# A change to a kernel

A Trainium2 kernel in Tile. Each change is traced through the code before it is run; then its result is given, and at the end why.

## The inputs

From the reference program:

~~~python
D_MODEL = 1024
BATCH = 1
SEQ = 512
DEPTH = 1
CHUNK = 64
POOL_WINDOWS = (2, 4, 8, 16)
N_POOL_GROUPS = len(POOL_WINDOWS)
POOL_WIDTH = D_MODEL // 2
POOL_GROUP_DIM = POOL_WIDTH // N_POOL_GROUPS
SSM_HEAD_DIM = 64
SSM_WIDTH = 3 * D_MODEL // 2
SSM_HEADS = SSM_WIDTH // SSM_HEAD_DIM
SSM_GROUPS = 4
SSM_STATE = 128
CONV_WIDTH = 4
MIX_WIDTH = POOL_WIDTH + SSM_WIDTH
CONV_CHANNELS = SSM_WIDTH + 2 * SSM_GROUPS * SSM_STATE
IN_PROJ_WIDTH = POOL_WIDTH + SSM_WIDTH + CONV_CHANNELS + SSM_HEADS
D_FF = 2816
FFN_RES_WEIGHT = 0.5
N_SUBLAYERS = 3
NORM_EPS = 1e-5
kernel_name = "hybrid_pool_ssd_macaron_adaln_block"
_first_inputs = setup_inputs
~~~

The reference program's inputs, by name, type and shape:

~~~text
x: float32 [1, 512, 1024]
c: float32 [1, 1024]
w_ada: float32 [1, 1024, 9216]
b_ada: float32 [1, 9216]
norm_g: float32 [1, 3, 1024]
ffn1_in: float32 [1, 1024, 5632]
ffn1_out: float32 [1, 2816, 1024]
w_in: float32 [1, 1024, 4632]
w_pool: float32 [1, 4, 128, 128]
pool_scale: float32 [1, 512]
conv_w: float32 [1, 4, 2560]
conv_b: float32 [1, 2560]
dt_bias: float32 [1, 24]
a_log: float32 [1, 24]
d_skip: float32 [1, 24]
ssm_norm_g: float32 [1, 1536]
w_out: float32 [1, 2048, 1024]
ffn2_in: float32 [1, 1024, 5632]
ffn2_out: float32 [1, 2816, 1024]
final_g: float32 [1024]
~~~

## The kernel

This version passes the check below.

~~~python
from contextlib import ExitStack
import numpy as np
import concourse.bass as bass
import concourse.tile as tile
from concourse import mybir
F32 = mybir.dt.float32
F32R = mybir.dt.float32r
I32 = mybir.dt.int32
AF = mybir.ActivationFunctionType
ALU = mybir.AluOpType
PSUM = bass.MemoryType.PSUM
P = 128
NT = 512
HT = 256
KD = 8
NPAIR = 22
PORTIONS = ((0, 8), (8, 16), (16, 22))
NHEAD = 24
NG = 4
NCHK = 4
EPS = 1e-5
NSTART = 3
RING = 6
RAW = 3
NBIG = 44
NTMP = 8
FULL = (0, NT)
HALVES = ((0, HT), (HT, NT))
C_C = 0
C_BADA = 8
C_NG = C_BADA + 72
C_FG = C_NG + 24
C_CW = C_FG + 8
C_CB = C_CW + 80
C_PS = C_CB + 20
C_SG = C_PS + 4
C_DS = C_SG + 12
C_DTB = C_DS + 12
C_AL = C_DTB + NHEAD
C_ID = C_AL + NHEAD
NVEC = C_ID + P
K_TRI = 0
K_MASK = 128
K_CNT = 640
K_SEL = 656
NCONST = K_SEL + NHEAD
class Weights:
    def __init__(self, nc, pool, units):
        self.nc, self.pool, self.units = nc, pool, units
        self.tiles = []
        self.used = 0
    def ensure(self, upto):
        nc = self.nc
        while len(self.tiles) < min(upto, len(self.units)):
            _, ap, n = self.units[len(self.tiles)]
            raw = self.pool.tile([P, 1024], F32, name="w_raw", tag="w_raw", bufs=RAW)
            lo = self.pool.tile([P, 1024], F32R, name="w_lo", tag="w_lo", bufs=RING)
            hi = self.pool.tile([P, 1024], F32R, name="w_hi", tag="w_hi", bufs=RING)
            nc.sync.dma_start(out=raw[:, :n], in_=ap)
            nc.scalar.copy(out=hi[:, :n], in_=raw[:, :n])
            nc.vector.tensor_tensor(out=lo[:, :n], in0=raw[:, :n], in1=hi[:, :n].bitcast(F32), op=ALU.subtract)
            self.tiles.append((hi, lo))
    def take(self, keys, ahead=RING):
        i = self.used
        self.ensure(max(i + len(keys), i + ahead))
        for j, key in enumerate(keys):
            assert self.units[i + j][0] == key, (self.units[i + j][0], key)
        self.used = i + len(keys)
        out = self.tiles[i:i + len(keys)]
        for j in range(i, i + len(keys)):
            self.tiles[j] = None
        return out
class Block:
    def __init__(self, ctx, tc, a):
        self.tc, self.nc, self.a = tc, tc.nc, a
        self.sb = ctx.enter_context(tc.tile_pool(name="sb", bufs=1))
        self.ps = ctx.enter_context(tc.tile_pool(name="ps", bufs=1, space=PSUM))
        self.W = Weights(self.nc, self.sb, self.plan())
        self.pending = None
    def big(self, dt=F32):
        return self.sb.tile([P, NT], dt, name="big", tag="big", bufs=NBIG)
    def tmp(self, dt=F32):
        return self.sb.tile([P, NT], dt, name="tmp", tag="tmp", bufs=NTMP)
    def bank(self, tag="mm"):
        return self.ps.tile([P, NT], F32, name="ps_" + tag, tag=tag, bufs={"mm": 4, "t": 2, "y": 2}[tag])
    def plan(self):
        a = self.a
        u = [(("s", k), a["w1s"][k], NSTART * 256) for k in range(KD)]
        def ffn(f, first):
            for pi, (p0, p1) in enumerate(PORTIONS):
                for j in range(max(p0, first), p1):
                    for ab in range(2):
                        u.append((("in", f, j, ab), a["ffn%d_in" % f][2 * j + ab], 1024))
                for m in range(KD):
                    u.append((("out", f, pi, m), a["ffn%d_out" % f][m, :, p0 * P:p1 * P], (p1 - p0) * P))
        def mix(t):
            u.append((("mix", t), a["w_in"][t], 1024))
        ffn(1, NSTART)
        for t in range(4):
            mix(t)
        u.append((("dt",), a["w_dt"], KD * NHEAD))
        for step in self.mixer_steps():
            if step[0] in ("conv", "z"):
                for t in self.mix_tiles(*step):
                    mix(t)
            elif step[0] == "out":
                k0, k1 = step[1], step[2]
                for m in range(KD):
                    u.append((("mo", k0, m), a["w_out"][m, :, k0 * P:k1 * P], (k1 - k0) * P))
        ffn(2, 0)
        return u
    @staticmethod
    def mixer_steps():
        return (("conv", 0), ("z", 0), ("ssd", 0), ("conv", 1), ("z", 1), ("out", 0, 7), ("ssd", 1),
                ("conv", 2), ("z", 2), ("ssd", 2), ("conv", 3), ("z", 3), ("ssd", 3), ("out", 7, 13), ("out", 13, 16))
    @staticmethod
    def mix_tiles(kind, g):
        if kind == "z":
            return [4 + 3 * g + i for i in range(3)]
        return [28 + g, 32 + g] + [16 + 3 * g + i for i in range(3)]
    def mm3(self, ps, w, wc, act, sl, first, last, mcols=P):
        hi, lo = w
        ahi, alo = act
        n = sl[1] - sl[0]
        s = slice(*sl)
        c = slice(wc * mcols, (wc + 1) * mcols)
        o = ps[0:mcols, 0:n]
        T = self.nc.tensor
        T.matmul(o, lhsT=hi[:, c], rhs=ahi[:, s], start=first, stop=False)
        T.matmul(o, lhsT=hi[:, c], rhs=alo[:, s], start=False, stop=False)
        T.matmul(o, lhsT=lo[:, c], rhs=ahi[:, s], start=False, stop=last)
    def split(self, src, hi, lo, sl=FULL):
        s = slice(*sl)
        n = sl[1] - sl[0]
        self.nc.scalar.copy(out=hi[:, s], in_=src[:, :n])
        self.nc.vector.tensor_tensor(out=lo[:, s], in0=src[:, :n], in1=hi[:, s].bitcast(F32), op=ALU.subtract)
    def inv_root(self, v, y, t, u):
        V = self.nc.vector
        V.tensor_scalar(out=y.bitcast(I32), in0=v.bitcast(I32), scalar1=-0.5, scalar2=float(0x5F3759DF),
                        op0=ALU.mult, op1=ALU.add)
        V.tensor_tensor(out=t, in0=y, in1=y, op=ALU.mult)
        V.tensor_tensor(out=t, in0=t, in1=v, op=ALU.mult)
        V.tensor_scalar(out=u, in0=t, scalar1=0.375, scalar2=-1.25, op0=ALU.mult, op1=ALU.add)
        V.tensor_tensor(out=u, in0=u, in1=t, op=ALU.mult)
        V.scalar_tensor_tensor(out=y, in0=u, scalar=1.875, in1=y, op0=ALU.add, op1=ALU.mult)
        V.tensor_tensor(out=t, in0=y, in1=y, op=ALU.mult)
        V.scalar_tensor_tensor(out=t, in0=t, scalar=-0.5, in1=v, op0=ALU.mult, op1=ALU.mult)
        V.scalar_tensor_tensor(out=y, in0=t, scalar=1.5, in1=y, op0=ALU.add, op1=ALU.mult)
    def rstd(self, acc, sl, count):
        nc = self.nc
        n = sl[1] - sl[0]
        ps = self.bank("t")
        nc.tensor.matmul(ps[:, :n], lhsT=self.ones, rhs=acc[:, sl[0]:sl[1]], start=True, stop=True)
        v, y, t, u = (self.tmp()[:, :n] for _ in range(4))
        nc.vector.tensor_scalar(out=v, in0=ps[:, :n], scalar1=1.0 / count, scalar2=EPS, op0=ALU.mult, op1=ALU.add)
        self.inv_root(v, y, t, u)
        return y
    def rstd_first(self, accs):
        nc = self.nc
        ps = self.bank("t")
        for c in range(NCHK):
            for i, acc in enumerate(accs):
                nc.tensor.matmul(ps[:, 2 * c:2 * c + 2], lhsT=acc[:, c * P:(c + 1) * P], rhs=self.ones[:, 0:2],
                                 start=i == 0, stop=i == len(accs) - 1)
        v, y, t, u = (self.sb.tile([P, 2 * NCHK], F32, name="root%d" % i) for i in range(4))
        nc.vector.tensor_scalar(out=v, in0=ps[:, 0:2 * NCHK], scalar1=1.0 / (KD * P), scalar2=EPS,
                                op0=ALU.mult, op1=ALU.add)
        self.inv_root(v, y, t, u)
        pb = self.bank("y")
        for c in range(NCHK):
            d = self.tmp()
            nc.vector.tensor_scalar(out=d[:, 0:P], in0=self.ident, scalar1=y[:, 2 * c:2 * c + 1], scalar2=None,
                                    op0=ALU.mult)
            nc.tensor.matmul(pb[:, c * P:(c + 1) * P], lhsT=self.ones, rhs=d[:, 0:P], start=True, stop=True)
        rs = self.big()
        nc.scalar.copy(out=rs, in_=pb)
        return rs
    def square_into(self, src, sl, acc, first):
        s = slice(*sl)
        if first:
            self.nc.scalar.activation(out=acc[:, s], in_=src, func=AF.Square)
            return
        q = self.tmp()[:, :sl[1] - sl[0]]
        self.nc.scalar.activation(out=q, in_=src, func=AF.Square)
        self.nc.vector.tensor_tensor(out=acc[:, s], in0=acc[:, s], in1=q, op=ALU.add)
    def ada_load(self, k):
        ws = []
        for q in range(4):
            w = self.big()
            self.nc.sync.dma_start(out=w, in_=self.a["ada0"][k, q])
            ws.append(w)
        self.W.ensure(k + 1)
        return ws
    def ada_first(self, k, ws):
        nc = self.nc
        pa = self.bank("t")
        for d in range(KD):
            o = 32 * (d % 4)
            nc.tensor.matmul(pa[o:o + 32, 0:HT], lhsT=self.sc32[:, d, :],
                             rhs=ws[d // 2][:, (d % 2) * HT:(d % 2 + 1) * HT], start=d < 4, stop=d >= 4)
        row = self.tmp()
        nc.scalar.copy(out=row[:, :HT], in_=pa[:, :HT])
        return row
    def ada_turn(self, k, row):
        nc = self.nc
        pt = self.bank("t")
        for j in range(2):
            nc.tensor.transpose(out=pt[:, j * P:(j + 1) * P], in_=row[:, j * P:(j + 1) * P], identity=self.ident)
        nc.vector.tensor_reduce(out=self.mod[:, 0:2, k],
                                in_=pt[:, :HT].rearrange("p (j q r) -> p j q r", j=2, r=32)[:, :, :, 0],
                                axis=mybir.AxisListType.X, op=ALU.add)
        nc.vector.tensor_tensor(out=self.mod[:, 0:2, k], in0=self.mod[:, 0:2, k], in1=self.bada[:, 0:2, k], op=ALU.add)
        nc.vector.scalar_tensor_tensor(out=self.gs[:, 0, k:k + 1], in0=self.mod[:, 1, k:k + 1], scalar=1.0,
                                       in1=self.ng[:, 0, k:k + 1], op0=ALU.add, op1=ALU.mult)
    def ada_rest(self):
        nc, V = self.nc, self.nc.vector
        for j in (2, 4, 3, 5, 7, 6, 8):
            row = None
            for h in range(2):
                acc = self.big()
                for q in range(KD):
                    w = self.big()
                    nc.sync.dma_start(out=w, in_=self.a["ada"][j - 2, h, q])
                    s = self.sc[:, q:q + 1]
                    if q == 0:
                        V.tensor_scalar(out=acc, in0=w, scalar1=s, scalar2=None, op0=ALU.mult)
                    else:
                        V.scalar_tensor_tensor(out=acc, in0=w, scalar=s, in1=acc, op0=ALU.mult, op1=ALU.add)
                    if q < KD - 1:
                        yield
                ps = self.bank("t")
                for i in range(4):
                    nc.tensor.matmul(ps[32 * i:32 * (i + 1), 0:P], lhsT=self.ones[:, 0:32],
                                     rhs=acc[:, i * P:(i + 1) * P], start=True, stop=True)
                row = self.tmp()
                nc.scalar.copy(out=row[:, 0:P], in_=ps[:, 0:P])
                for i in range(4):
                    o = 64 * h + 16 * i
                    nc.gpsimd.dma_start(out=self.mod[o:o + 16, j, :],
                                        in_=row[32 * i:32 * i + 1, 0:P].rearrange("o (p k) -> o p k", k=KD))
                if h == 0:
                    yield
            m = self.mod[:, j, :]
            V.tensor_tensor(out=m, in0=m, in1=self.bada[:, j, :], op=ALU.add)
            sub, typ = divmod(j, 3)
            if typ == 1:
                V.scalar_tensor_tensor(out=self.gs[:, sub, :], in0=m, scalar=1.0, in1=self.ng[:, sub, :],
                                       op0=ALU.add, op1=ALU.mult)
            elif typ == 2 and sub != 1:
                V.tensor_scalar(out=m, in0=m, scalar1=0.5, scalar2=None, op0=ALU.mult)
            yield
    def pump(self, n):
        for _ in range(n):
            next(self.bg, None)
    def modulate(self, sub, k, sl, rs, h, t=None):
        nc = self.nc
        n = sl[1] - sl[0]
        if t is None:
            t = self.tmp()[:, :n]
            nc.vector.tensor_tensor(out=t, in0=self.x[:, k, sl[0]:sl[1]], in1=rs, op=ALU.mult)
        h32 = self.tmp()[:, :n]
        nc.scalar.activation(out=h32, in_=t, func=AF.Identity, scale=self.gs[:, sub, k:k + 1],
                             bias=self.mod[:, 3 * sub, k:k + 1])
        self.split(h32, h[k][0], h[k][1], sl)
    def new_h(self):
        return [(self.big(F32R), self.big(F32R)) for _ in range(KD)]
    def norm_h(self, sub, halves=HALVES):
        h = self.new_h()
        with self.tc.high_priority():
            for sl in halves:
                rs = self.rstd(self.sacc, sl, KD * P)
                for k in range(KD):
                    self.modulate(sub, k, sl, rs, h)
        return h
    def add_out(self, ps, m, sl, gate, stats):
        n = sl[1] - sl[0]
        xs = self.x[:, m, sl[0]:sl[1]]
        self.nc.vector.scalar_tensor_tensor(out=xs, in0=ps[:, :n], scalar=self.mod[:, gate, m:m + 1], in1=xs,
                                            op0=ALU.mult, op1=ALU.add)
        if stats:
            self.square_into(xs, sl, self.sacc, m == 0)
    def out_proj(self, keys, acts, gate, last, late):
        nk = len(acts)
        full = KD - late if last else KD
        for m in range(full):
            (w,) = self.W.take(keys[m:m + 1])
            ps = self.bank()
            for k in range(nk):
                self.mm3(ps, w, k, acts[k], FULL, k == 0, k == nk - 1)
            self.add_out(ps, m, FULL, gate, last)
            self.pump(3)
        if full == KD:
            return
        ws = self.W.take(keys[full:])
        for sl in HALVES:
            for m in range(full, KD):
                ps = self.bank()
                for k in range(nk):
                    self.mm3(ps, ws[m - full], k, acts[k], sl, k == 0, k == nk - 1)
                self.add_out(ps, m, sl, gate, True)
    def glu(self, pa, pb, sl, g):
        nc = self.nc
        n = sl[1] - sl[0]
        sa = self.tmp()[:, :n]
        nc.scalar.activation(out=sa, in_=pa[:, :n], func=AF.Silu)
        g32 = self.tmp()[:, :n]
        nc.vector.tensor_tensor(out=g32, in0=sa, in1=pb[:, :n], op=ALU.mult)
        self.split(g32, g[0], g[1], sl)
    def new_act(self):
        return self.big(F32R), self.big(F32R)
    def pair(self, f, j, h, g):
        wa, wb = self.W.take([("in", f, j, 0), ("in", f, j, 1)])
        pa, pb = self.bank(), self.bank()
        for ps, w in ((pa, wa), (pb, wb)):
            for k in range(KD):
                self.mm3(ps, w, k, h[k], FULL, k == 0, k == KD - 1)
        self.glu(pa, pb, FULL, g)
    def pairs_by_halves(self, f, js, h, gs):
        ws = self.W.take([("in", f, j, ab) for j in js for ab in range(2)])
        for sl in HALVES:
            pss = [self.bank() for _ in ws]
            for k in range(KD):
                for ps, w in zip(pss, ws):
                    self.mm3(ps, w, k, h[k], sl, k == 0, k == KD - 1)
            for i, g in enumerate(gs):
                self.glu(pss[2 * i], pss[2 * i + 1], sl, g)
    def ffn(self, f, h, gate, first, pumps):
        for pi, (p0, p1) in enumerate(PORTIONS):
            gs = {j: self.new_act() for j in range(p0, p1)} if pi else self.g0
            j = p0 if pi else first
            while j < p1:
                if f == 2 and j == 0:
                    self.pairs_by_halves(f, (0, 1), h, (gs[0], gs[1]))
                    j = 2
                    continue
                self.pair(f, j, h, gs[j])
                self.pump(pumps + (pi == 0))
                j += 1
            last = pi == len(PORTIONS) - 1
            self.out_proj([("out", f, pi, m) for m in range(KD)], [gs[j] for j in range(p0, p1)], gate, last, 4)
    def start(self):
        nc, sb, a = self.nc, self.sb, self.a
        V, S = nc.vector, nc.scalar
        vec = sb.tile([P, NVEC], F32, name="vec")
        cst = sb.tile([P, NCONST], F32, name="cst")
        self.wpool = sb.tile([P, NT], F32, name="wpool")
        self.x = sb.tile([P, KD, NT], F32, name="x")
        for k in range(KD):
            nc.sync.dma_start(out=self.x[:, k, :], in_=a["x"][:, k, :])
            if k == 2:
                nc.sync.dma_start(out=vec, in_=a["vec"])
        self.cst = cst
        self.vec = vec
        self.bada = vec[:, C_BADA:C_BADA + 72].rearrange("p (j k) -> p j k", k=KD)
        self.ng = vec[:, C_NG:C_NG + 24].rearrange("p (j k) -> p j k", k=KD)
        self.ident = vec[:, C_ID:C_ID + P]
        self.tri = cst[:, K_TRI:K_TRI + P]
        ones = sb.tile([P, P], F32, name="ones")
        V.memset(ones, 1.0)
        self.ones = ones
        self.sc = sb.tile([P, KD], F32, name="sc")
        S.activation(out=self.sc, in_=vec[:, C_C:C_C + KD], func=AF.Silu)
        self.sc32 = sb.tile([P, KD, 32], F32, name="sc32")
        V.tensor_copy(out=self.sc32, in_=self.sc.broadcast_to([P, KD, 32]))
        self.mod = sb.tile([P, 9, KD], F32, name="mod")
        self.gs = sb.tile([P, 3, KD], F32, name="gs")
        self.sacc = sb.tile([P, NT], F32, name="sacc")
        warm = self.bank("y")
        for i in range(20):
            nc.tensor.matmul(warm[:, 0:P], lhsT=ones, rhs=ones, start=True, stop=True)
        accs = [self.sacc] + [self.big() for _ in range(2)]
        for k in range(KD):
            self.square_into(self.x[:, k, :], FULL, accs[max(0, k - 5)], k == 0 or k > 5)
        with self.tc.high_priority():
            rs = self.rstd_first(accs)
        h = self.new_h()
        pss = [self.bank() for _ in range(4)] + [self.bank("y") for _ in range(2)]
        rows, ts = {}, {}
        def load(k):
            if k < KD:
                rows[k] = self.ada_first(k, self.ada_load(k))
            else:
                self.W.ensure(k + 1)
        def scaled(k):
            ts[k] = self.tmp()
            V.tensor_tensor(out=ts[k], in0=self.x[:, k, :], in1=rs, op=ALU.mult)
        load(0)
        scaled(0)
        load(1)
        self.ada_turn(0, rows[0])
        self.modulate(0, 0, FULL, rs, h, ts[0])
        scaled(1)
        load(2)
        self.ada_turn(1, rows[1])
        self.modulate(0, 1, FULL, rs, h, ts[1])
        for k in range(KD):
            (w,) = self.W.take([("s", k)], ahead=1)
            for i in range(2 * NSTART):
                self.mm3(pss[i], w, i, h[k], FULL, k == 0, k == KD - 1)
                if i == 2 and k + 2 < KD:
                    scaled(k + 2)
                    self.ada_turn(k + 2, rows[k + 2])
                    self.modulate(0, k + 2, FULL, rs, h, ts[k + 2])
            load(k + 3)
        self.g0 = {j: self.new_act() for j in range(*PORTIONS[0])}
        for j in range(NSTART):
            self.glu(pss[2 * j], pss[2 * j + 1], FULL, self.g0[j])
        nc.sync.dma_start(out=cst, in_=a["cst"])
        nc.sync.dma_start(out=self.wpool, in_=a["w_pool"])
        self.bg = self.ada_rest()
        return h
    def mix_tile(self, t, h):
        (w,) = self.W.take([("mix", t)])
        ps = self.bank()
        for k in range(KD):
            self.mm3(ps, w, k, h[k], FULL, k == 0, k == KD - 1)
        return ps
    def pool_in(self, h):
        nc = self.nc
        ws = self.W.take([("mix", t) for t in range(4)])
        us = [self.big() for _ in range(4)]
        for sl in HALVES:
            pss = [self.bank() for _ in ws]
            for k in range(KD):
                for ps, w in zip(pss, ws):
                    self.mm3(ps, w, k, h[k], sl, k == 0, k == KD - 1)
            for ps, u in zip(pss, us):
                nc.scalar.copy(out=u[:, sl[0]:sl[1]], in_=ps[:, :HT])
        return us
    def pool_mix(self, us, acts):
        nc, V = self.nc, self.nc.vector
        for i, u in enumerate(us):
            win = 2 << i
            s, step = u, 1
            while step < win:
                d = self.tmp()
                V.tensor_tensor(out=d[:, step:], in0=s[:, step:], in1=s[:, :NT - step], op=ALU.add)
                V.tensor_copy(out=d[:, :step], in_=s[:, :step])
                s, step = d, 2 * step
            d = self.tmp()
            e = win - 1
            V.scalar_tensor_tensor(out=d[:, e:], in0=s[:, e:], scalar=1.0 / win, in1=u[:, e:],
                                   op0=ALU.mult, op1=ALU.subtract)
            V.tensor_tensor(out=d[:, :e], in0=s[:, :e], in1=self.cst[:, K_CNT:K_CNT + e], op=ALU.mult)
            V.tensor_tensor(out=d[:, :e], in0=d[:, :e], in1=u[:, :e], op=ALU.subtract)
            ps = self.bank("t")
            nc.tensor.matmul(ps, lhsT=self.wpool[:, i * P:(i + 1) * P], rhs=d, start=True, stop=True)
            m = self.tmp()
            nc.scalar.activation(out=m, in_=ps, func=AF.Identity, scale=self.vec[:, C_PS + i:C_PS + i + 1])
            self.split(m, *acts[i])
    def dt_all(self, h):
        nc, V, S, T = self.nc, self.nc.vector, self.nc.scalar, self.nc.tensor
        sb = self.sb
        (w,) = self.W.take([("dt",)])
        ps = self.bank()
        for k in range(KD):
            self.mm3(ps, w, k, h[k], FULL, k == 0, k == KD - 1, mcols=NHEAD)
        raw = self.tmp()
        S.copy(out=raw[0:NHEAD, :], in_=ps[0:NHEAD, :])
        pt = self.bank("t")
        NC = NCHK * NHEAD
        for c in range(NCHK):
            T.transpose(out=pt[:, c * NHEAD:(c + 1) * NHEAD], in_=raw[0:NHEAD, c * P:(c + 1) * P],
                        identity=self.ident[0:NHEAD, 0:NHEAD])
        def col(name):
            return sb.tile([P, NCHK, NHEAD], F32, name=name)
        def flat(t):
            return t.rearrange("p c h -> p (c h)")
        def rep(ap):
            return ap.rearrange("p (o h) -> p o h", o=1).broadcast_to([P, NCHK, NHEAD])
        ea = sb.tile([P, NHEAD], F32, name="ea")
        self.tc.keep_in_program_order(S.activation(out=ea, in_=self.vec[:, C_AL:C_AL + NHEAD], func=AF.Exp))
        xb, e, r, s, s2, p = (col("dt%d" % i) for i in range(6))
        V.tensor_tensor(out=xb, in0=pt[:, :NC].rearrange("p (c h) -> p c h", h=NHEAD),
                        in1=rep(self.vec[:, C_DTB:C_DTB + NHEAD]), op=ALU.add)
        V.scalar_tensor_tensor(out=e, in0=xb, scalar=-1.0, in1=xb, op0=ALU.mult, op1=ALU.min)
        S.activation(out=e, in_=e, func=AF.Exp)
        V.tensor_scalar(out=r, in0=e, scalar1=2.0, scalar2=None, op0=ALU.add)
        V.reciprocal(out=r, in_=r)
        V.tensor_tensor(out=s, in0=e, in1=r, op=ALU.mult)
        V.tensor_tensor(out=s2, in0=s, in1=s, op=ALU.mult)
        V.tensor_scalar(out=p, in0=s2, scalar1=1.0 / 15, scalar2=None, op0=ALU.mult)
        for n in (13, 11, 9, 7, 5, 3):
            V.scalar_tensor_tensor(out=p, in0=p, scalar=1.0 / n, in1=s2, op0=ALU.add, op1=ALU.mult)
        V.scalar_tensor_tensor(out=p, in0=p, scalar=1.0, in1=s, op0=ALU.add, op1=ALU.mult)
        V.tensor_scalar(out=xb, in0=xb, scalar1=0.0, scalar2=None, op0=ALU.max)
        self.dt = col("dt")
        V.scalar_tensor_tensor(out=self.dt, in0=p, scalar=2.0, in1=xb, op0=ALU.mult, op1=ALU.add)
        a2 = sb.tile([P, NCHK, 56], F32, name="a2")
        V.memset(a2, 0.0)
        for o in (0, 32):
            V.scalar_tensor_tensor(out=a2[:, :, o:o + NHEAD], in0=self.dt, scalar=-1.0, in1=rep(ea),
                                   op0=ALU.mult, op1=ALU.mult)
        pc = self.bank("t")
        T.matmul(pc[:, 0:NC], lhsT=self.tri, rhs=a2[:, :, 0:NHEAD], start=True, stop=True)
        pe = self.bank("t")
        T.matmul(pe[:, 0:NC], lhsT=self.ones, rhs=a2[:, :, 0:NHEAD], start=True, stop=True)
        self.ncs = col("ncs")
        S.mul(out=flat(self.ncs), in_=pc[:, 0:NC], mul=-1.0)
        self.dst = col("dst")
        V.tensor_tensor(out=flat(self.dst), in0=pe[:, 0:NC], in1=flat(self.ncs), op=ALU.add)
        S.activation(out=self.dst, in_=self.dst, func=AF.Exp)
        self.dec = col("dec")
        S.activation(out=flat(self.dec), in_=pe[:, 0:NC], func=AF.Exp)
        pr = self.bank("t")
        for c in range(NCHK):
            T.matmul(pr[0:56, c * P:(c + 1) * P], lhsT=a2[:, c, :], rhs=self.tri, start=True, stop=True)
        self.csr = sb.tile([56, NT], F32R, name="csr")
        S.copy(out=self.csr, in_=pr[0:56, :])
        V.tensor_tensor(out=self.csr[32:56, :], in0=pr[32:56, :], in1=self.csr[32:56, :].bitcast(F32),
                        op=ALU.subtract)
        self.sel = sb.tile([56, NHEAD], F32R, name="sel")
        S.copy(out=self.sel, in_=self.cst[0:56, K_SEL:K_SEL + NHEAD])
        self.selp = sb.tile([56, NHEAD, 64], F32R, name="selp")
        V.tensor_copy(out=self.selp, in_=self.cst[0:56, K_SEL:K_SEL + NHEAD].broadcast_to([56, NHEAD, 64]))
        self.maskr = sb.tile([P, NT], F32R, name="maskr")
        S.copy(out=self.maskr, in_=self.cst[:, K_MASK:K_MASK + NT])
        self.idr = sb.tile([P, P], F32R, name="idr")
        S.copy(out=self.idr, in_=self.ident)
    def conv(self, g, h):
        nc, V, S = self.nc, self.nc.vector, self.nc.scalar
        outs = []
        for t in self.mix_tiles("conv", g):
            i = t - 16
            ps = self.mix_tile(t, h)
            acc = self.tmp()
            def tap(j):
                return self.vec[:, C_CW + 4 * i + j:C_CW + 4 * i + j + 1]
            S.activation(out=acc, in_=ps, func=AF.Identity, scale=tap(3), bias=self.vec[:, C_CB + i:C_CB + i + 1])
            for s in range(1, 4):
                V.scalar_tensor_tensor(out=acc[:, s:], in0=ps[:, :NT - s], scalar=tap(3 - s), in1=acc[:, s:],
                                       op0=ALU.mult, op1=ALU.add)
            o = self.big()
            S.activation(out=o, in_=acc, func=AF.Silu)
            outs.append(o)
        return outs
    def ssd(self, g, bc, xss, zs, acts):
        nc, V, S, T = self.nc, self.nc.vector, self.nc.scalar, self.nc.tensor
        bt, ct = bc
        def c_(c):
            return slice(c * P, (c + 1) * P)
        pt = self.bank("t")
        for c in range(NCHK):
            T.transpose(out=pt[:, c_(c)], in_=bt[:, c_(c)], identity=self.ident)
        btok = self.big()
        S.copy(out=btok, in_=pt)
        pt = self.bank("t")
        for c in range(NCHK):
            T.matmul(pt[:, c_(c)], lhsT=bt[:, c_(c)], rhs=ct[:, c_(c)], start=True, stop=True)
        sc = self.big()
        S.copy(out=sc, in_=pt)
        ys = []
        acc = self.big()
        for i in range(3):
            h0 = 6 * g + 2 * i
            xs = xss[i]
            def heads(t, c0=0, c1=NCHK):
                return t[:, c0:c1, h0:h0 + 2].broadcast_to([P, c1 - c0, 2, 64])
            def v4(t):
                return t.rearrange("p (c h d) -> p c h d", h=2, d=64)
            pt = self.bank("t")
            for c in range(NCHK):
                T.transpose(out=pt[:, c_(c)], in_=xs[:, c_(c)], identity=self.ident)
            xd = self.big()
            V.tensor_tensor(out=v4(xd), in0=v4(pt), in1=heads(self.dt), op=ALU.mult)
            xe = self.big()
            V.tensor_tensor(out=v4(xe[:, :3 * P]), in0=v4(xd[:, :3 * P]), in1=heads(self.dst, 0, 3), op=ALU.mult)
            pst = self.bank("t")
            for c in range(3):
                T.matmul(pst[:, c_(c)], lhsT=btok[:, c_(c)], rhs=xe[:, c_(c)], start=True, stop=True)
            st = self.big()
            S.copy(out=st[:, c_(0)], in_=pst[:, c_(0)])
            for c in (1, 2):
                V.tensor_tensor(out=v4(st[:, c_(c)]), in0=v4(st[:, c_(c - 1)]), in1=heads(self.dec, c, c + 1),
                                op=ALU.mult)
                V.tensor_tensor(out=st[:, c_(c)], in0=st[:, c_(c)], in1=pst[:, c_(c)], op=ALU.add)
            yd = self.bank("y")
            for r in range(2):
                hd = h0 + r
                pd = self.bank("t")
                T.matmul(pd, lhsT=self.idr, rhs=self.maskr, start=True, stop=False)
                T.matmul(pd, lhsT=self.sel[:, hd:hd + 1].broadcast_to([56, P]), rhs=self.csr, start=False, stop=True)
                e = self.big()
                for c in range(NCHK):
                    S.activation(out=e[:, c_(c)], in_=pd[:, c_(c)], func=AF.Exp, bias=self.ncs[:, c, hd:hd + 1])
                m = self.big()
                V.tensor_tensor(out=m, in0=e, in1=sc, op=ALU.mult)
                for c in range(NCHK):
                    T.matmul(yd[64 * r:64 * (r + 1), c_(c)], lhsT=xd[:, c * P + 64 * r:c * P + 64 * (r + 1)],
                             rhs=m[:, c_(c)], start=True, stop=True)
            yo = self.bank("y")
            for c in range(3):
                T.matmul(yo[:, c_(c)], lhsT=st[:, c_(c)], rhs=ct[:, c_(c + 1)], start=True, stop=True)
            pe = self.bank("t")
            T.matmul(pe[:, :3 * P], lhsT=self.selp[:, h0:h0 + 2, :], rhs=self.csr[:, P:], start=True, stop=True)
            ec = self.tmp()
            S.activation(out=ec[:, :3 * P], in_=pe[:, :3 * P], func=AF.Exp)
            y = self.big()
            q = 3 * g + i
            V.scalar_tensor_tensor(out=y, in0=xs, scalar=self.vec[:, C_DS + q:C_DS + q + 1], in1=yd,
                                   op0=ALU.mult, op1=ALU.add)
            V.tensor_tensor(out=ec[:, :3 * P], in0=ec[:, :3 * P], in1=yo[:, :3 * P], op=ALU.mult)
            V.tensor_tensor(out=y[:, P:], in0=y[:, P:], in1=ec[:, :3 * P], op=ALU.add)
            V.tensor_tensor(out=y, in0=y, in1=zs[i], op=ALU.mult)
            self.square_into(y, FULL, acc, i == 0)
            ys.append(y)
        rs = self.rstd(acc, FULL, 3 * P)
        for i, y in enumerate(ys):
            q = 3 * g + i
            V.scalar_tensor_tensor(out=y, in0=y, scalar=self.vec[:, C_SG + q:C_SG + q + 1], in1=rs,
                                   op0=ALU.mult, op1=ALU.mult)
            self.split(y, *acts[i])
    def mixer(self, h):
        nc, sb = self.nc, self.sb
        us = self.pool_in(h)
        self.dt_all(h)
        acts = {i: self.new_act() for i in range(4)}
        self.pool_mix(us, acts)
        conv, z = {}, {}
        for step in self.mixer_steps():
            kind, g = step[0], step[1]
            if kind == "conv":
                conv[g] = self.conv(g, h)
            elif kind == "z":
                z[g] = []
                for t in self.mix_tiles("z", g):
                    ps = self.mix_tile(t, h)
                    o = self.big()
                    nc.scalar.activation(out=o, in_=ps, func=AF.Silu)
                    z[g].append(o)
                self.pump(2)
            elif kind == "ssd":
                o = [self.new_act() for _ in range(3)]
                for i in range(3):
                    acts[4 + 3 * g + i] = o[i]
                self.ssd(g, conv[g][:2], conv[g][2:], z[g], o)
            else:
                k0, k1 = step[1], step[2]
                last = k1 == 16
                self.out_proj([("mo", k0, m) for m in range(KD)], [acts[k] for k in range(k0, k1)], 5, last, 4)
    def finish(self):
        nc = self.nc
        for sl in HALVES:
            s = slice(*sl)
            rs = self.rstd(self.sacc, sl, KD * P)
            for k in range(KD):
                o = self.x[:, k, s]
                nc.vector.scalar_tensor_tensor(out=o, in0=o, scalar=self.vec[:, C_FG + k:C_FG + k + 1], in1=rs,
                                               op0=ALU.mult, op1=ALU.mult)
                nc.sync.dma_start(out=self.a["out"][:, k, s], in_=o)
    def run(self):
        h = self.start()
        self.ffn(1, h, 2, NSTART, 3)
        self.pump(1000)
        h = self.norm_h(1)
        self.mixer(h)
        h = self.norm_h(2)
        self.g0 = {j: self.new_act() for j in range(*PORTIONS[0])}
        self.ffn(2, h, 8, 0, 0)
        self.finish()
def constants():
    c = np.zeros((P, NCONST), np.float32)
    m, l = np.arange(P)[:, None], np.arange(P)[None, :]
    c[:, K_TRI:K_TRI + P] = m <= l
    c[:, K_MASK:K_MASK + NT] = np.tile(np.where(m <= l, 0.0, -1e30), (1, NCHK))
    c[:, K_CNT:K_CNT + 16] = 1.0 / np.arange(1, 17)
    for h in range(NHEAD):
        c[[h, 32 + h], K_SEL + h] = 1.0
    return c
def arrange(inputs):
    v = {n: np.asarray(a) for n, a in inputs.items()}
    a = {}
    a["x"] = v["x"][0].T.reshape(KD, P, NT).transpose(1, 0, 2)
    def cols(t):
        return t.reshape(-1, P).T
    vec = [cols(v["c"][0]), cols(v["b_ada"][0]), cols(v["norm_g"][0].reshape(-1)), cols(v["final_g"]),
           v["conv_w"][0].reshape(4, 20, P).transpose(2, 1, 0).reshape(P, 80), cols(v["conv_b"][0]),
           cols(v["pool_scale"][0]), cols(v["ssm_norm_g"][0]), cols(np.repeat(v["d_skip"][0], 64)),
           np.tile(v["dt_bias"][0], (P, 1)), np.tile(v["a_log"][0], (P, 1)),
           np.eye(P, dtype=np.float32)]
    a["vec"] = np.concatenate(vec, axis=1)
    assert a["vec"].shape == (P, NVEC)
    a["cst"] = constants()
    wa = v["w_ada"][0].reshape(KD, P, 9, KD, P)
    a["ada0"] = wa[:, :, 0:2].transpose(3, 1, 0, 2, 4).reshape(KD, P, 4, NT).transpose(0, 2, 1, 3)
    a["ada"] = wa[:, :, 2:].transpose(2, 0, 1, 4, 3).reshape(7, KD, P, 2, NT).transpose(0, 3, 1, 2, 4)
    def w_in(t):
        t = t[0].reshape(KD, P, 2, NPAIR, P)
        return t.transpose(3, 2, 1, 0, 4).reshape(2 * NPAIR, P, KD * P)
    def w_out(t):
        return t[0].reshape(-1, P, KD, P).transpose(2, 1, 0, 3).reshape(KD, P, -1)
    a["ffn1_in"] = w_in(v["ffn1_in"])
    a["w1s"] = a["ffn1_in"][:2 * NSTART].reshape(2 * NSTART, P, KD, P).transpose(2, 1, 0, 3).reshape(KD, P, -1)
    a["ffn2_in"] = w_in(v["ffn2_in"])
    a["ffn1_out"] = w_out(v["ffn1_out"])
    a["ffn2_out"] = w_out(v["ffn2_out"])
    a["w_out"] = w_out(v["w_out"])
    wi = v["w_in"][0]
    a["w_in"] = wi[:, :36 * P].reshape(KD, P, 36, P).transpose(2, 1, 0, 3).reshape(36, P, KD * P)
    a["w_dt"] = wi[:, 36 * P:].reshape(KD, P, NHEAD).transpose(1, 0, 2).reshape(P, KD * NHEAD)
    a["w_pool"] = v["w_pool"][0].transpose(1, 0, 2).reshape(P, NT)
    return {n: np.ascontiguousarray(t) for n, t in a.items()}
def kernel(**inputs):
    import concourse.bacc as bacc
    from concourse.bass_utils import run_bass_kernel_spmd
    nc = bacc.Bacc("TRN2", target_bir_lowering=False, num_devices=1)
    arrays, aps = {}, {}
    for name, t in arrange(inputs).items():
        arrays["in_%s_dram" % name] = t
        aps[name] = nc.dram_tensor("in_%s_dram" % name, t.shape, mybir.dt.from_np(t.dtype), kind="ExternalInput").ap()
    aps["out"] = nc.dram_tensor("out_0_dram", (P, KD, NT), F32, kind="ExternalOutput").ap()
    with tile.TileContext(nc) as tc, tc.manual_schedule(engines={mybir.EngineType.SP}), ExitStack() as ctx:
        Block(ctx, tc, aps).run()
    r = run_bass_kernel_spmd(nc, [arrays], core_ids=[0])
    out = r.results[0]["out_0_dram"]
    return np.ascontiguousarray(out.transpose(1, 0, 2).reshape(KD * P, NT).T)[None]
~~~

## The check

Each version is built for the chip and then run in the instruction-level simulator with its race detector on. The run must end, and the outputs must be finite and agree with the reference within bounds. A version can fail by a data race, a semaphore race, a deadlock, NaN or inf, wrong values, a read of memory that it has not written, or a refusal by the build. The simulator fills memory that was never written with NaN and refuses most reads of bytes that still belong to an earlier tile. Tile gives a tile its slot at its first write; tiles of one tag take their slots in the order in which the code first writes them, while other ready work may be reordered; a deadlock over slots is found when the kernel is built.

## Change 1, to the kernel above

~~~diff
--- before.py
+++ after.py
@@ -47,16 +47,24 @@
 class Weights:
     def __init__(self, nc, pool, units):
         self.nc, self.pool, self.units = nc, pool, units
+        self.raw = []
         self.tiles = []
         self.used = 0
+    def load(self, upto):
+        while len(self.raw) < min(upto, len(self.units)):
+            _, ap, n = self.units[len(self.raw)]
+            raw = self.pool.tile([P, 1024], F32, name="w_raw", tag="w_raw", bufs=RAW)
+            self.nc.sync.dma_start(out=raw[:, :n], in_=ap)
+            self.raw.append(raw)
     def ensure(self, upto):
         nc = self.nc
         while len(self.tiles) < min(upto, len(self.units)):
-            _, ap, n = self.units[len(self.tiles)]
-            raw = self.pool.tile([P, 1024], F32, name="w_raw", tag="w_raw", bufs=RAW)
+            i = len(self.tiles)
+            n = self.units[i][2]
+            self.load(i + 1)
+            raw, self.raw[i] = self.raw[i], None
+            hi = self.pool.tile([P, 1024], F32R, name="w_hi", tag="w_hi", bufs=RING)
             lo = self.pool.tile([P, 1024], F32R, name="w_lo", tag="w_lo", bufs=RING)
-            hi = self.pool.tile([P, 1024], F32R, name="w_hi", tag="w_hi", bufs=RING)
-            nc.sync.dma_start(out=raw[:, :n], in_=ap)
             nc.scalar.copy(out=hi[:, :n], in_=raw[:, :n])
             nc.vector.tensor_tensor(out=lo[:, :n], in0=raw[:, :n], in1=hi[:, :n].bitcast(F32), op=ALU.subtract)
             self.tiles.append((hi, lo))
@@ -158,23 +166,25 @@
     def rstd_first(self, accs):
         nc = self.nc
         ps = self.bank("t")
-        for c in range(NCHK):
-            for i, acc in enumerate(accs):
-                nc.tensor.matmul(ps[:, 2 * c:2 * c + 2], lhsT=acc[:, c * P:(c + 1) * P], rhs=self.ones[:, 0:2],
-                                 start=i == 0, stop=i == len(accs) - 1)
-        v, y, t, u = (self.sb.tile([P, 2 * NCHK], F32, name="root%d" % i) for i in range(4))
-        nc.vector.tensor_scalar(out=v, in0=ps[:, 0:2 * NCHK], scalar1=1.0 / (KD * P), scalar2=EPS,
-                                op0=ALU.mult, op1=ALU.add)
+        na = len(accs)
+        for i, acc in enumerate(accs):
+            for c in range(NCHK):
+                nc.tensor.matmul(ps[:, na * c + i:na * c + i + 1], lhsT=acc[:, c * P:(c + 1) * P],
+                                 rhs=self.ones[:, 0:1], start=True, stop=True)
+        v, y, t, u = (self.sb.tile([P, NCHK], F32, name="root%d" % i) for i in range(4))
+        nc.vector.tensor_reduce(out=v, in_=ps[:, 0:na * NCHK].rearrange("p (c i) -> p c i", i=na),
+                                axis=mybir.AxisListType.X, op=ALU.add)
+        nc.vector.tensor_scalar(out=v, in0=v, scalar1=1.0 / (KD * P), scalar2=EPS, op0=ALU.mult, op1=ALU.add)
         self.inv_root(v, y, t, u)
         pb = self.bank("y")
         for c in range(NCHK):
             d = self.tmp()
-            nc.vector.tensor_scalar(out=d[:, 0:P], in0=self.ident, scalar1=y[:, 2 * c:2 * c + 1], scalar2=None,
+            nc.vector.tensor_scalar(out=d[:, 0:P], in0=self.ident, scalar1=y[:, c:c + 1], scalar2=None,
                                     op0=ALU.mult)
             nc.tensor.matmul(pb[:, c * P:(c + 1) * P], lhsT=self.ones, rhs=d[:, 0:P], start=True, stop=True)
         rs = self.big()
         nc.scalar.copy(out=rs, in_=pb)
-        return rs
+        return pb, rs
     def square_into(self, src, sl, acc, first):
         s = slice(*sl)
         if first:
@@ -189,7 +199,7 @@
             w = self.big()
             self.nc.sync.dma_start(out=w, in_=self.a["ada0"][k, q])
             ws.append(w)
-        self.W.ensure(k + 1)
+        self.W.load(k + 1)
         return ws
     def ada_first(self, k, ws):
         nc = self.nc
@@ -368,40 +378,43 @@
         warm = self.bank("y")
         for i in range(20):
             nc.tensor.matmul(warm[:, 0:P], lhsT=ones, rhs=ones, start=True, stop=True)
-        accs = [self.sacc] + [self.big() for _ in range(2)]
+        accs = [self.sacc] + [self.big() for _ in range(3)]
         for k in range(KD):
-            self.square_into(self.x[:, k, :], FULL, accs[max(0, k - 5)], k == 0 or k > 5)
-        with self.tc.high_priority():
-            rs = self.rstd_first(accs)
-        h = self.new_h()
-        pss = [self.bank() for _ in range(4)] + [self.bank("y") for _ in range(2)]
-        rows, ts = {}, {}
+            self.square_into(self.x[:, k, :], FULL, accs[max(0, k - 4)], k == 0 or k > 4)
+        loads = {}
         def load(k):
             if k < KD:
-                rows[k] = self.ada_first(k, self.ada_load(k))
+                loads[k] = self.ada_load(k)
             else:
-                self.W.ensure(k + 1)
-        def scaled(k):
-            ts[k] = self.tmp()
-            V.tensor_tensor(out=ts[k], in0=self.x[:, k, :], in1=rs, op=ALU.mult)
-        load(0)
-        scaled(0)
-        load(1)
-        self.ada_turn(0, rows[0])
-        self.modulate(0, 0, FULL, rs, h, ts[0])
-        scaled(1)
-        load(2)
-        self.ada_turn(1, rows[1])
-        self.modulate(0, 1, FULL, rs, h, ts[1])
+                self.W.load(k + 1)
+        def prepare(k):
+            t = self.tmp()
+            V.tensor_tensor(out=t, in0=self.x[:, k, :], in1=rs if k else early, op=ALU.mult)
+            self.ada_turn(k, rows[k])
+            self.modulate(0, k, FULL, rs, h, t)
+            self.W.ensure(k + 1)
+        rows = {}
+        h = self.new_h()
+        for k in range(3):
+            load(k)
+        early, rs = self.rstd_first(accs)
+        rows[0] = self.ada_first(0, loads[0])
+        prepare(0)
+        rows[1] = self.ada_first(1, loads[1])
+        prepare(1)
+        rows[2] = self.ada_first(2, loads[2])
+        pss = [self.bank() for _ in range(4)] + [self.bank("y") for _ in range(2)]
         for k in range(KD):
+            load(k + 3)
             (w,) = self.W.take([("s", k)], ahead=1)
             for i in range(2 * NSTART):
                 self.mm3(pss[i], w, i, h[k], FULL, k == 0, k == KD - 1)
                 if i == 2 and k + 2 < KD:
-                    scaled(k + 2)
-                    self.ada_turn(k + 2, rows[k + 2])
-                    self.modulate(0, k + 2, FULL, rs, h, ts[k + 2])
-            load(k + 3)
+                    prepare(k + 2)
+                elif i == 2:
+                    self.W.ensure(k + 3)
+            if k + 3 < KD:
+                rows[k + 3] = self.ada_first(k + 3, loads[k + 3])
         self.g0 = {j: self.new_act() for j in range(*PORTIONS[0])}
         for j in range(NSTART):
             self.glu(pss[2 * j], pss[2 * j + 1], FULL, self.g0[j])
@@ -649,7 +662,9 @@
                                                op0=ALU.mult, op1=ALU.mult)
                 nc.sync.dma_start(out=self.a["out"][:, k, s], in_=o)
     def run(self):
-        h = self.start()
+        E = mybir.EngineType
+        with self.tc.manual_schedule(engines={E.PE, E.Activation, E.DVE, E.SP}):
+            h = self.start()
         self.ffn(1, h, 2, NSTART, 3)
         self.pump(1000)
         h = self.norm_h(1)
~~~

### Trace

**Step 1. Hunks in order.**
- `Weights`: `load` now issues the raw DMA alone into tag `w_raw` (3 slots) and appends to `self.raw`. `ensure` consumes `self.raw[i]`, and `hi` is created before `lo`.
- `rstd_first`: one-column matmuls into 16 columns of a `t` bank, a `tensor_reduce` to `[P, 4]`, roots of width 4. It returns the `y` bank `pb` as well as `rs`.
- `ada_load`: calls `W.load` instead of `W.ensure`.
- `start`: four accumulators, `prepare` replaces `scaled` plus turn plus modulate, and loads are split from `ada_first`.
- `run`: `start` sits inside a manual schedule of PE, Activation, DVE and SP.

**Step 2. Raw ring.** Do raw DMAs on SP wait for a conversion that is issued later and depends on them? The first three `load(k)` calls write raw 0, 1, 2. `prepare(0)` runs `ensure(1)` and `prepare(1)` runs `ensure(2)`, so raw 0 and 1 are converted.
- k=0: `load(3)` writes raw 3 in raw 0's slot, whose readers are already in the code. At i=2, `prepare(2)` converts raw 2.
- k=4: `load(7)` needs raw 4's slot, converted by `prepare(4)` at k=2.
- k=5: `load(8)` takes the else branch, `W.load(9)`, on raw 5's slot, converted at k=3.
- k=6 and 7: `W.load(10)` and `W.load(11)`. `elif i == 2: self.W.ensure(k + 3)` converts 8 and 9, while raws 6 and 7 were converted at k=4 and 5.

On leaving, 11 raws are loaded and 10 converted. The next `take` calls `ensure(14)`; for i=10, `load(11)` does nothing and raw 10 is still held. Each later raw is loaded immediately before its conversion. No index is skipped and no `None` is read.

**Step 3. hi and lo rings.** With six slots, `ensure(k+3)` writes tile k+2 over tile k-4, whose matmuls precede it in PE order. The last, tile 9, replaces tile 3, used at k=3. `take([("s", k)], ahead=1)` needs only tile k, already there. The hi/lo swap touches two separate tags, and `lo` reads `hi` after it is written. Closed.

**Step 4. Accumulators.** `accs[max(0, k - 4)]`: k=0..4 go to `sacc`; 5, 6, 7 go to 1, 2, 3. The first flag `k == 0 or k > 4` makes each of those an overwrite. Every accumulator is fully written before its matmul, and the four hold all eight squares.

**Step 5. Root matmuls.** `ps[:, na * c + i:na * c + i + 1]` with na=4 covers columns 0 to 15, each once. Does `start=True` on all of them lose data? The Trainium skill's PSUM page states that the flag clears bits over the bank, not data, and nothing here accumulates. Earlier columns keep their values. The operands are fp32, M=128, N=1, output on a 4-byte boundary. The view `(c i)` with i=4 groups the four partial sums of chunk c, and the reduction runs along the free axis. `v` is `[P, 4]` fp32, then scaled in place; `y[:, c:c + 1]` matches. A reduction from PSUM to SBUF on DVE has a single PSUM input, so it is legal.

**Step 6. `early`.** `in1=rs if k else early` reads `pb` in PSUM while `in0` is `x` in SBUF. That is at most one PSUM tensor, which the rule permits. ACT also reads `pb` for `rs`. Could the two reads collide on one bank? The PSUM page warns that read against read does collide across engines. Both reads go through the same tile, and Tile puts any same-bank pair of two engines within a tensor in order, so it emits a wait between them. The values equal those of `rs`.

**Step 7. PSUM slots under fixed order.** Tag `y`: `warm`, then `pb`, then two `pss` tiles first written at k=0, i=4 and i=5. `warm` ends with its 20 matmuls; `pb` ends with the ACT copy and the DVE read in `prepare(0)`, both before. Tag `t`: `ps`, pa0, pt0, pa1, pt1, pa2, pt2, and so on. Each third tile needs the one two earlier. pt0 needs `ps` freed by the reduce; pa1 needs pa0 freed by the row copy, which pt0's transposes already await; pt1 needs pt0 freed by its reduce. The accumulating `pss` banks are not of tag `t`, so the transposes at i=2 do not clear their bits.

**Step 8. Strict order on the four engines: is there a cycle?**
- PE: warm, root, broadcasts, ada 0, turn 0, ada 1, turn 1, ada 2, then k=0 matmuls 0 to 2, turn 2, the remaining three, ada 3.
- ACT: squares, `rs`, row 0, h32 and hi of 0, weight 0, row 1, the same for 1, row 2, h32 of 2.
- DVE: the scaling, then turn reduce, `gs`, lo, weight lo.

Turn 2 needs row 2, which needs ada 2: all earlier. k=0 needs h[0] and weight 0, both earlier. Middle, k=4: turn 6 needs row 6, from ada 6 at the end of k=3, whose load was at the head of k=3. Last, k=7: no `prepare`, only `ensure(10)`. Every edge points backwards in code order.

**Step 9. `big` and `tmp` slots.** First writes: three accumulators, 12 ada tiles, `rs`, h0 and h1 make 20. Then per k, four ada tiles and two of h: 26, 32, 38, 44 after k=3. `load(7)` at k=4 needs four more: the accumulators end in `rstd_first` and ada tile 0 in `ada_first(0)`, both earlier. The rest fit likewise. `tmp`: four squares, four diagonals, then row, t, h32 per k, with at most about two sets live within eight slots. No stall.

**Step 10. Names and nesting.** `rs`, `early` and `rows` are closure variables set before `prepare(0)` runs. `loads[k + 3]` is set at the head of the same trip. The inner manual schedule is nested within the outer one for SP; how the builder restores it is not in the printed lines. The roots get narrower, and the other tags keep their counts.

**Step 11. Weighing.** No fault survives. The riskiest new access is the DVE read of `pb` beside the ACT copy, closed by Tile's same-bank ordering and by both accesses preceding `pss`. What remains is the nested schedule and the one-column matmul, neither of which a printed rule forbids. The forecast is a pass.

Verdict before the run: it passes the check (chance of passing: 82 in 100).

### Result

The version passed the check.

## Why change 1 passed

A near version deadlocked:

~~~text
DeadlockException: Deadlock detected!
Tile ps_y_287 (needed by I-329, InstMatmult from kernel.py::137) is waiting for a slot of tag 'y' of pool 'ps' (bufs=2); all of that tag's slots are held by ps_y_204, ps_y_286.
If the tiles on a line above must be live at the same time, raise bufs= for their tag or give some of them another tag.
  line 723, in kernel: with tile.TileContext(nc) as tc, tc.manual_schedule(engines={mybir.EngineType.SP}), ExitStack() as ctx:
~~~

From that version to this one:

~~~diff
--- before.py
+++ after.py
@@ -167,19 +167,23 @@
         nc = self.nc
         ps = self.bank("t")
+        na = len(accs)
         for i, acc in enumerate(accs):
             for c in range(NCHK):
-                nc.tensor.matmul(ps[:, 2 * c:2 * c + 2], lhsT=acc[:, c * P:(c + 1) * P], rhs=self.ones[:, 0:2],
-                                 start=i == 0, stop=i == len(accs) - 1)
-        v, y, t, u = (self.sb.tile([P, 2 * NCHK], F32, name="root%d" % i) for i in range(4))
-        nc.vector.tensor_scalar(out=v, in0=ps[:, 0:2 * NCHK], scalar1=1.0 / (KD * P), scalar2=EPS,
-                                op0=ALU.mult, op1=ALU.add)
+                nc.tensor.matmul(ps[:, na * c + i:na * c + i + 1], lhsT=acc[:, c * P:(c + 1) * P],
+                                 rhs=self.ones[:, 0:1], start=True, stop=True)
+        v, y, t, u = (self.sb.tile([P, NCHK], F32, name="root%d" % i) for i in range(4))
+        nc.vector.tensor_reduce(out=v, in_=ps[:, 0:na * NCHK].rearrange("p (c i) -> p c i", i=na),
+                                axis=mybir.AxisListType.X, op=ALU.add)
+        nc.vector.tensor_scalar(out=v, in0=v, scalar1=1.0 / (KD * P), scalar2=EPS, op0=ALU.mult, op1=ALU.add)
         self.inv_root(v, y, t, u)
         pb = self.bank("y")
         for c in range(NCHK):
             d = self.tmp()
-            nc.vector.tensor_scalar(out=d[:, 0:P], in0=self.ident, scalar1=y[:, 2 * c:2 * c + 1], scalar2=None,
+            nc.vector.tensor_scalar(out=d[:, 0:P], in0=self.ident, scalar1=y[:, c:c + 1], scalar2=None,
                                     op0=ALU.mult)
             nc.tensor.matmul(pb[:, c * P:(c + 1) * P], lhsT=self.ones, rhs=d[:, 0:P], start=True, stop=True)
-        return pb
+        rs = self.big()
+        nc.scalar.copy(out=rs, in_=pb)
+        return pb, rs
     def square_into(self, src, sl, acc, first):
         s = slice(*sl)
@@ -386,5 +390,5 @@
         def prepare(k):
             t = self.tmp()
-            V.tensor_tensor(out=t, in0=self.x[:, k, :], in1=rs, op=ALU.mult)
+            V.tensor_tensor(out=t, in0=self.x[:, k, :], in1=rs if k else early, op=ALU.mult)
             self.ada_turn(k, rows[k])
             self.modulate(0, k, FULL, rs, h, t)
@@ -394,5 +398,5 @@
         for k in range(3):
             load(k)
-        rs = self.rstd_first(accs)
+        early, rs = self.rstd_first(accs)
         rows[0] = self.ada_first(0, loads[0])
         prepare(0)
~~~

The weakest place is tag `y`, whose count is `"y": 2`. At k=0, `pss[4]` and `pss[5]` need both slots, so the root bank `pb` must be released before matmul i=5. The lines that ensure this are `rs = self.big()`, `nc.scalar.copy(out=rs, in_=pb)` and `in1=rs if k else early`: the only reads of `pb` are the ACT copy and `prepare(0)`, both ahead of `pss` in code order. Later scalings read SBUF.

The near version had `return pb` and `in1=rs` for every k, so `pb` stayed live until `prepare(7)`, at k=5. Its message says `ps_y_287`, needed by I-329, waits while `ps_y_204` and `ps_y_286` hold the tag; by the order of the `bank("y")` calls these are `pss[5]`, `pb` and `pss[4]`, since the last two `y` tiles of `start` are made one after the other and `pb` before them. With PE in program order, the transposes of `prepare(3)` come after k=0, i=5. DVE, also in order, cannot pass the reduce of turn 3 to reach the reads of `pb` in `prepare(4)` onward. So `pb` waits for PE and PE waits for `pb`.

The deciding rule comes from the message and the code: a tile keeps its slot until its last reader, and here the engines keep written order. The narrower root sums in the same hunk play no part in the deadlock. They do remove another fault of the near version: with `for i` outside `for c`, each `start=i == 0` matmul clears the written bits of the whole bank, so the matmuls of i=1 would overwrite the sums of the earlier chunks instead of adding to them.

The trace in hindsight. The forecast was right. Step 7 decided it: `pb` "ends with the ACT copy and the DVE read in `prepare(0)`, both before". Step 8 supplied the fixed engine order that makes this sufficient. The recounts agree: 11 raws loaded and 10 converted on leaving, tile 9 over tile 3, 20 `big` tiles and 44 after k=3.

Step 9's "at most about two sets live" is an estimate, and step 10 left the nested schedule's restoration open as an unprinted builder matter. The pass shows that neither of them, nor the one-column matmuls, caused a failure in the build or the simulator; it does not confirm the estimated count. Step 6 rests on Tile ordering two engines on one bank; the pass proves nothing about the chip there (not run).

To carry over. When a change fixes the engines' order and lets readers use a PSUM tile directly, find that tile's last reader and check that it does not depend on an instruction behind the one needing the tile's slot. Here an SBUF copy for the later readers released the bank in time.
